# A change to a kernel

A Trainium2 kernel in raw Bass. Each change is traced through the code before it is run; then its result is given, and at the end why.

## The inputs

From the reference program:

~~~python
D_MODEL = 1024
BATCH = 1
SEQ = 512
DEPTH = 1
DEC_BATCH = 8
DEC_SEQ = 16
PAST_LEN = 256
CHUNK = 64
Q_BLOCK = 128
MLSTM_WIDTH = D_MODEL // 2
DIFF_WIDTH = D_MODEL - MLSTM_WIDTH
MLSTM_V_DIM = 128
MLSTM_QK_DIM = MLSTM_V_DIM // 2
N_MLSTM_HEADS = MLSTM_WIDTH // MLSTM_V_DIM
DIFF_V_DIM = 128
DIFF_QK_DIM = DIFF_V_DIM // 2
N_DIFF_HEADS = DIFF_WIDTH // DIFF_V_DIM
ROPE_DIM = DIFF_QK_DIM // 4
ROPE_THETA = 500000.0
D_FF = 2816
N_ADA = 9
NORM_EPS = 1e-6
PROJ_SIZES = (N_MLSTM_HEADS * MLSTM_QK_DIM, N_MLSTM_HEADS * MLSTM_QK_DIM, N_MLSTM_HEADS * MLSTM_V_DIM,
              MLSTM_WIDTH, N_MLSTM_HEADS, N_MLSTM_HEADS,
              N_DIFF_HEADS * 2 * DIFF_QK_DIM, N_DIFF_HEADS * 2 * DIFF_QK_DIM, N_DIFF_HEADS * DIFF_V_DIM)
kernel_name = 'hybrid_mlstm_diffattn_streaming_step'
_drawn_inputs = setup_inputs
def setup_inputs(seed: int = 0) -> dict:
    key = jax.random.key(seed)
    ks = jax.random.split(key, 24)
    f32 = jnp.float32
    def nrm(k, shape, s):
        return jax.random.normal(k, shape, f32) * s
    return {
        'x_prompt': nrm(ks[0], (BATCH, SEQ, D_MODEL), 1.0),
        'x_sample': nrm(ks[1], (DEC_BATCH, DEC_SEQ, D_MODEL), 1.0),
        'cache_k': nrm(ks[2], (DEPTH, DEC_BATCH, PAST_LEN, N_DIFF_HEADS, 2 * DIFF_QK_DIM), 1.0),
        'cache_v': nrm(ks[3], (DEPTH, DEC_BATCH, PAST_LEN, N_DIFF_HEADS, DIFF_V_DIM), 1.0),
        'state_C': nrm(ks[4], (DEPTH, DEC_BATCH, N_MLSTM_HEADS, MLSTM_V_DIM, MLSTM_QK_DIM), 0.3),
        'state_n': nrm(ks[5], (DEPTH, DEC_BATCH, N_MLSTM_HEADS, MLSTM_QK_DIM), 1.0),
        'state_m': nrm(ks[6], (DEPTH, DEC_BATCH, N_MLSTM_HEADS), 0.5),
        'c_prompt': nrm(ks[7], (BATCH, D_MODEL), 1.0),
        'c_sample': nrm(ks[8], (DEC_BATCH, D_MODEL), 1.0),
        'w_ada': nrm(ks[9], (DEPTH, D_MODEL, N_ADA * D_MODEL), D_MODEL ** -0.5),
        'b_ada': nrm(ks[10], (DEPTH, N_ADA * D_MODEL), 0.01),
        'g_norm': 1.0 + nrm(ks[11], (DEPTH, 6, D_MODEL), 0.05),
        'w_ffn1_in': nrm(ks[12], (DEPTH, D_MODEL, 2 * D_FF), D_MODEL ** -0.5),
        'w_ffn1_out': nrm(ks[13], (DEPTH, D_FF, D_MODEL), D_FF ** -0.5),
        'w_in': nrm(ks[14], (DEPTH, D_MODEL, PROJ_WIDTH), D_MODEL ** -0.5),
        'b_igate': nrm(ks[15], (DEPTH, N_MLSTM_HEADS), 0.1),
        'b_fgate': jnp.linspace(3.0, 6.0, N_MLSTM_HEADS, dtype=f32)[None, :] + nrm(ks[16], (DEPTH, N_MLSTM_HEADS), 0.1),
        'g_mlstm': 1.0 + nrm(ks[17], (DEPTH, N_MLSTM_HEADS, MLSTM_V_DIM), 0.05),
        'g_diff': 1.0 + nrm(ks[18], (DEPTH, N_DIFF_HEADS, DIFF_V_DIM), 0.05),
        'lambda_qk': nrm(ks[19], (DEPTH, 4, DIFF_QK_DIM), 0.1),
        'w_out': nrm(ks[20], (DEPTH, D_MODEL, D_MODEL), D_MODEL ** -0.5),
        'w_ffn2_in': nrm(ks[21], (DEPTH, D_MODEL, 2 * D_FF), D_MODEL ** -0.5),
        'w_ffn2_out': nrm(ks[22], (DEPTH, D_FF, D_MODEL), D_FF ** -0.5),
    }
def setup_inputs(seed=0):
    import zlib
    import numpy as np
    out = dict(_drawn_inputs(seed))
    spreads = {}
    factors = {'b_igate': 8.0, 'g_mlstm': 4.234, 'g_diff': 2.87}
    for name, (base, spread) in spreads.items():
        noise = np.random.default_rng([zlib.crc32(name.encode()), seed]).standard_normal(out[name].shape)
        drawn = base * np.exp(spread * noise) if base else spread * noise
        out[name] = __import__('jax').numpy.asarray(drawn.astype(out[name].dtype))
    for name, factor in factors.items():
        out[name] = (out[name] * factor).astype(out[name].dtype)
    return out
~~~

## The kernel

This version passes the check below. Parts that the changes do not touch are left out, as marked.

~~~python
from contextlib import ExitStack
import concourse.bass as bass
from concourse import mybir
P = 128
D = 1024
KT = D // P
SEQ, DB, DS, PAST = 512, 8, 16, 256
TOK = SEQ + DB * DS
NT = TOK // P
NTP = SEQ // P
HALF = TOK // 2
DFF = 2816
# ... lines 13 to 15 left out
HM = HD = 4
DQ, DV = 64, 128
EPS = 1e-6
LAM_INIT = 0.8 - 0.6
SCALE = float(DQ) ** -0.5
# ... lines 21 to 67 left out
def chain(eng, done):
    count = [0]
    def link(ins):
        count[0] += 1
        ins.then_inc(done, 1)
        eng.wait_ge(done, count[0])
        return ins
    return link
# ... lines 76 to 81 left out
AXX = mybir.AxisListType.X
F32 = mybir.dt.float32
F32R = mybir.dt.float32r
KB = 1024
def build(nc, i, o):
    with ExitStack() as ctx:
        base = (nc.sbuf_base + 31) // 32 * 32
        def at(name, off, shape, dt=F32):
            return nc.alloc_sbuf_tensor_at(name, shape, dt, offset=base + off)
        def sem(name):
            return ctx.enter_context(nc.semaphore(name))
        X = at("resid", 0, [P, NT, D])
# ... lines 94 to 99 left out
        FIX = 193 * KB
        CON = at("const", FIX, [P, CW])
        off = FIX + CW * 4
# ... lines 103 to 117 left out
        SCA = fixed("scale_t", [P, KT, NB])
# ... lines 119 to 125 left out
        LS = fixed("lambda_s", [P, 16])
# ... lines 127 to 135 left out
        SIL = at("silu_gate", 2 * HSTEP, [P, TOK])
# ... lines 137 to 141 left out
        ASTH = at("act_hi", 128 * KB, [P, 2, TOK], F32R)
        ASTL = at("act_lo", 133 * KB, [P, 2, TOK], F32R)
        Y = at("y", 108 * KB, [P, NT, D])
        ACTT = at("act_t", 138 * KB, [P, FT, TOK])
        XN = at("x_norm", 138 * KB, [P, NT, D])
        V = at("modulated", 158 * KB, [P, 4, TOK])
        CALL = at("c_all", 138 * KB, [NB, D])
        CSI = at("c_silu", 142 * KB, [NB, D])
# ... lines 150 to 152 left out
        GB = at("gate_rows", 20 * KB, [P, 2, D])
        GATE_BUF = [(GSP, GSS, GB),
                    (at("gate_bc_prompt1", 164 * KB, [P, KT, P]), at("gate_bc_sample1", 168 * KB, [P, KT, P]),
                     at("gate_rows1", 172 * KB, [P, 2, D])),
                    (GSP, GSS, GB)]
        M0 = 108 * KB
        MQG = at("mq_gates", M0, [P, NT, 264]); M0 += 264 * NT * 4
        MK = at("mk", M0, [P, NT, 256]); M0 += 5 * KB
        MQT = at("mq_t", M0, [P, 2, TOK]); M0 += 5 * KB
        MKT = at("mk_t", M0, [P, 2, TOK]); M0 += 5 * KB
        QST = at("mq_scaled_t", M0, [P, 2, SEQ]); M0 += 4 * KB
        MVX = at("mv_ones", M0, [P, NT, HM, DV + 1]); M0 += NT * HM * (DV + 1) * 4 + 16
        OG = at("o_gate", M0, [P, NT, 512]); M0 += 10 * KB
        DV0 = M0
        DVT = at("dv", M0, [P, NT, 512]); M0 += 10 * KB
        DQT = at("dq_t", M0, [P, HD, TOK]); M0 += 10 * KB
        DKT = at("dk_t", M0, [P, HD, TOK]); M0 += 10 * KB
# ... lines 170 to 175 stand in the diff
        N0 = 32 * KB + 512
        ARG = [at("w_arg0", N0, [P, HM, P]), at("w_arg1", 24 * KB, [P, HM, P])]; N0 += 2 * KB
        KBM = [at("k_by_batch0", N0 - 2 * KB, [P, DB, DQ]), at("k_by_batch1", 22 * KB, [P, DB, DQ])]
        ST = at("s_t", N0, [P, HM, P]); N0 += 2 * KB
        KW = at("k_weighted", N0, [P, HM, DQ]); N0 += KB
        CTX = at("state_t", N0, [P, 2, DV + 1]); N0 += 1056
        SC = at("state_c", N0, [P, HM, DB, DQ]); N0 += 8 * KB
        SCT = at("state_ct", N0, [P, DB // 2, HM, DV + 1]); N0 += 8256
        QB = at("q_by_batch", N0, [P, DB, DQ]); N0 += 2 * KB
        NROW = at("state_n_rows", N0 - 2 * KB, [32, P])
        QBT = [at("q_by_batch_t0", N0, [P, DB // 2, P]), at("q_by_batch_t1", 20 * KB, [P, DB // 2, P])]; N0 += 2 * KB
        assert N0 <= 60 * KB, N0
        ROWA, ROWB, ROWI, ROWR = (at(n, DV0 + 2560 * k, [HM, TOK]) for k, n in enumerate(("row_a", "row_b", "row_inter", "row_rows")))
        ROWM = at("row_m", M0 - 2560, [HM, TOK])
        S0 = AROW0
        COLA = at("col_a", S0, [P, NT, HM]); S0 += 96
        COLE = at("col_exp", S0, [P, 3, NT, HM]); S0 += 256
        WSR = at("seg_rows", S0, [HM, 96]); S0 += 384
        WSB = at("seg_bc", S0, [P, 40]); S0 += 160
        WS8 = at("seg_by_batch", S0, [DB, HM]); S0 += 32
        DEN = at("denominators", S0, [P, NT, HM]); S0 += 96
# ... lines 197 to 201 left out
        KC = [at("k_cache0", A0, [P, 2, 512]), at("k_cache1", A0 + 4 * KB, [P, 2, 512]), at("k_cache2", C3, [P, 2, 512])]; A0 += 8 * KB
        VC = [at("v_cache0", A0, [P, 2, 512]), at("v_cache1", A0 + 4 * KB, [P, 2, 512]), at("v_cache2", C3 + 4 * KB, [P, 2, 512])]; A0 += 8 * KB
        KCT = [at("k_cache_t0", A0, [P, HD, PAST]), at("k_cache_t1", 20 * KB, [P, HD, PAST])]; A0 += 4 * KB
        QBD = at("q_blocks", A0, [P, DB, HD, 32]); A0 += 4 * KB
# ... lines 206 to 212 stand in the diff
        B0 = 108 * KB + 264 * NT * 4 + 5 * KB
        PTS = at("probs_s_t", B0, [P, 3, P]); B0 += 1536
        MX = at("max_den", B0, [P, 32]); B0 += 128
        MR = at("combine", B0, [P, P]); B0 += 512
# ... lines 217 to 222 stand in the diff
        ident = CON[:, CI:CI + P]
        small_landed = sem("small_landed")
        x_landed = sem("x_landed")
        c_silu = sem("c_silu")
# ... lines 227 to 279 left out
        g_free = sem("g_free")
# ... lines 281 to 284 left out
        rope_t = sem("rope_t")
# ... lines 286 to 294 left out
        gb_landed = sem("gb_landed")
# ... lines 296 to 326 left out
        g_lam_landed = sem("g_lam_landed")
        p_scores = sem("p_scores")
        p_max = sem("p_max")
        p_exp = sem("p_exp")
        p_comb = sem("p_comb")
# ... lines 332 to 334 left out
        p_copied = sem("p_copied")
        kc_landed = [sem(f"kc_landed{s}") for s in range(3)]
        vc_landed = [sem(f"vc_landed{s}") for s in range(3)]
        poold = sem("pool_chain")
# ... lines 339 to 343 left out
        s_max = sem("s_max")
# ... lines 345 to 401 left out
        def sample_heads(T, k):
            cols = T[:, k:k + 4, SEQ:TOK]
# ... lines 404 to 408 left out
        def _(sp):
# ... lines 410 to 449 left out
            def ffn_out_loads(f):
                for half in range(2):
# ... lines 452 to 463 left out
                    elif half == 0:
# ... lines 465 to 480 left out
            def mixer_loads():
                sp.wait_ge(g_bank, 7 * NT)
                for h in range(HM):
                    sp.dma_start(SC[:, h, :, :], i["state_C"].rearrange("l b h v d -> h v (l b) d")[h]).then_inc(mst_landed, 16)
                nsrc = i["state_n"].rearrange("l b h d -> (l b h) d")
                sp.dma_start(NROW[:, 0:DQ], nsrc).then_inc(mst_landed, 16)
# ... lines 487 to 494 stand in the diff
            sp.dma_start(LAM[:, :, :].rearrange("p a d -> p (a d)"), i["lambda_qk"].rearrange("l a d -> l (a d)").to_broadcast([P, 4 * DQ])).then_inc(g_lam_landed, 16)
            with nc.allow_non_contiguous_dma(reason="a few numbers"):
                sp.dma_start(WSR[:, 0:DB], i["state_m"].rearrange("l b h -> (l h) b")).then_inc(gb_landed, 16)
                sp.dma_start(WSR[:, 8:9], i["b_igate"].rearrange("l h -> h l")).then_inc(gb_landed, 16)
                sp.dma_start(WSR[:, 9:10], i["b_fgate"].rearrange("l h -> h l")).then_inc(gb_landed, 16)
            sp.wait_ge(a_mm, FT + ADA_OUT)
            for s in range(2):
# ... lines 502 to 508 stand in the diff
                    sp.wait_ge(g_hi[s], g)
                    sp.wait_ge(g_lo[s], g)
                    v = grp_view(RAW, s, n)
# ... lines 512 to 520 left out
            def values_load(b):
                sp.dma_start(VC[b % 3][:, :, :], v_cache[:, b, :, :]).then_inc(vc_landed[b % 3], 16)
                sp.dma_start(VN[b % 3][:, :], DVT[b * DS:(b + 1) * DS, NTP, :]).then_inc(vc_landed[b % 3], 16)
            for b in range(3):
                if b == 2:
                    sp.wait_ge(p_tr, NTP * HD)
                    sp.wait_ge(p_o, NTP * HD)
# ... lines 528 to 544 left out
            for t in range(NT):
                sp.wait_ge(x_new, 2 * NT + t + 1)
                dst = o["y_prompt"].rearrange("b (t p) d -> (b t) p d", p=P)[t] if t < NTP else o["y_sample"].rearrange("b s d -> (b s) d")
                sp.dma_start(dst, X[:, t, :]).then_inc(y_out, 16)
            sp.wait_ge(y_out, 16 * NT)
        @block.scalar
        def _(act):
            link = chain(act, actc)
# ... lines 553 to 555 left out
            act.activation(CT[:, :, 0:NB], PS[:, 7, 0:KT * NB].rearrange("p (k b) -> p k b", k=KT), ACT.Copy).then_inc(c_silu, 1)
            def norm_rows(p):
                for t in range(NT):
# ... lines 559 to 562 left out
                    act.activation(XN[:, t, :], X[:, t, :], ACT.Square, accum_out=SS[:, 0, t:t + 1]).then_inc(x_sq, 1)
# ... lines 564 to 566 left out
                for t in range(NT - 2, NT):
                    act.activation(XN[:, t, :], X[:, t, :], ACT.Copy, scale=RS[:, 0, t:t + 1]).then_inc(x_norm, 1)
            act.wait_ge(c_tr, 2)
            norm_rows(0)
            def ada_row(n):
                act.wait_ge(a_mm, n + 1)
                act.wait_ge(a_tr, n)
                act.activation(AROW[:, 1, :], PS[:, 5, 0:ADA_COLS], ACT.Copy).then_inc(a_row, 1)
            def norm(p, between=None):
# ... lines 576 to 594 left out
                for k in range(KT):
                    in_pairs = p == 0 and k % 2 == 0
                    if in_pairs:
# ... lines 598 to 601 left out
                        act.activation(AROW[:, :, :].rearrange("p s n -> p (s n)"), PS[:, 7, :], ACT.Copy).then_inc(e_row, 1)
# ... lines 603 to 606 left out
                    act.activation(modulated(p, k)[:, 0:SEQ], PS[:, 4 + k % 2, :], ACT.Identity, bias=shift[:, k, :],
                                   scale=SCA[:, k, 0:1]).then_inc(v_p, 1)
# ... lines 609 to 613 left out
            def plain_hi(j, f, m):
# ... lines 615 to 617 left out
                act.activation(WHF[:, PLAIN[m][j], :, :], (A11, A12, A21, A22)[j], ACT.Copy).then_inc(w_hi, 1)
# ... lines 619 to 623 left out
            def sums_hi(f, n):
                act.wait_ge(t_sums, 4 * (4 * f + n + 1))
                act.activation(HH[n][:, 3:7, :], TS[n][:, :, :], ACT.Copy).then_inc(h_hi, 1)
            def weight_hi(j, f, r):
# ... lines 628 to 637 left out
                act.activation(WHF[:, j, :, :], W_SOURCE[j], ACT.Copy).then_inc(w_hi, 1)
# ... lines 639 to 641 left out
            def ffn_turn(f, r, ada, weights=True):
# ... lines 643 to 648 left out
                act.activation(P1S[:, :], PS[:, 0, 0:HALF], ACT.Copy).then_inc(f_cp, 1)
# ... lines 650 to 683 left out
            def out_hi(s, t, n):
                act.wait_ge(k_landed[s], 16 * (n + 1))
                act.wait_ge(k_mm[s], n)
                act.activation(WH[:, 0, s * 1024:s * 1024 + 512], RAW[:, 0, s * 1024:s * 1024 + 512], ACT.Copy).then_inc(k_hi[s], 1)
                act.activation(ASTH[:, s, :], ACTT[:, bass.ds(2 * t + s, 1), :].rearrange("p a n -> p (a n)"), ACT.Copy).then_inc(k_hi[s], 1)
            def roots_table():
                act.activation(WARM[:, :], CON[:, CONE:CONE + 1], ACT.Sqrt)
            def gate_evac(r, js):
                for j in js:
                    act.wait_ge(gate_mm, 4 * r + j + 1)
                    act.activation(GATE_BUF[r][2][:, j // 2, 512 * (j % 2):512 * (j % 2) + 512], PS[:, 5 + j % 3, :], ACT.Copy).then_inc(gate_rows, 1)
            def y_squares(r, half, done):
                for t in range(NT):
                    act.wait_ge(*done(t))
                    act.activation(Y[:, t, half * 512:(half + 1) * 512], PS[:, t, :], ACT.Square, accum_out=SS[:, 1 + half, t:t + 1]).then_inc(y_sq, 1)
# ... lines 699 to 742 left out
            def grp_hi(g, s):
                n = 4 * GROUPS[g][2]
                act.wait_ge(g_landed[s], 16 * (g + 2))
                act.activation(WH[:, s, 0:n], RAW[:, s, 0:n], ACT.Copy).then_inc(g_hi[s], 1)
# ... lines 747 to 749 left out
            def evac(g, t, out, cols, func=ACT.Copy, scale=1.0):
                act.wait_ge(g_bank, NT * g + t + 1)
                act.activation(out, cols, func, scale=scale).then_inc(g_free, 1)
            def log_forget():
                act.wait_ge(gates_row, 4)
                link(act.activation(ROWI[:, :], ROWB[:, :], ACT.Abs))
                link(act.activation(ROWI[:, :], ROWI[:, :], ACT.Exp, scale=-1.0))
                act.activation(ROWR[:, :], ROWI[:, :], ACT.Ln, bias=1.0).then_inc(ln_f, 1)
            def gate_columns():
                act.wait_ge(lam_s, 1)
                act.activation(LS[:, 2:4], LS[:, 0:2], ACT.Exp).then_inc(seg_exp, 1)
                act.wait_ge(seg_arg, 1)
                act.activation(WSR[:, 36:48], WSR[:, 24:36], ACT.Exp).then_inc(seg_exp, 1)
                act.wait_ge(cols_tr, 1)
                act.activation(COLA[:, :, :], PS[:, 7, 0:NT * HM].rearrange("p (t h) -> p t h", t=NT), ACT.Copy).then_inc(cols_exp, 1)
                act.activation(COLE[:, :, :, :].rearrange("p a t h -> p (a t h)"), PS[:, 7, NT * HM:4 * NT * HM], ACT.Exp).then_inc(cols_exp, 1)
            for g in range(7):
                if g < 6:
# ... lines 768 to 770 left out
                    act.activation(WH[:, 0, 0:n], RAW[:, 0, 0:n], ACT.Copy).then_inc(g_hi[0], 1)
                if g == 4:
                    gate_columns()
                for t in range(NT):
                    ps = PS[:, t, :]
                    if g == 0:
                        evac(g, t, MQG[:, t, :], ps[:, 0:264])
                    elif g == 1:
                        evac(g, t, MK[:, t, :], ps[:, 0:256], scale=DQ ** -0.5)
                    elif g == 2:
                        evac(g, t, MVX[:, t, :, 0:DV], ps.rearrange("p (h v) -> p h v", h=HM))
                    elif g == 3:
                        evac(g, t, OG[:, t, :], ps, ACT.Sigmoid)
                    elif g in (4, 5):
# ... lines 785 to 789 left out
                        evac(g, t, DQK[:, r % 2, :], ps)
                    else:
                        act.wait_ge(cols_tr, 1)
                        act.wait_ge(rows_ready, 1)
                        evac(g, t, DVT[:, t, :], ps)
                if g < 6:
                    act.wait_ge(g_landed[1], 16 * (g + 3))
                    act.wait_ge(g_bank, NT * (g + 1))
                    act.activation(WH[:, 1, 0:n], RAW[:, 1, 0:n], ACT.Copy).then_inc(g_hi[1], 1)
                if g == 1:
                    log_forget()
            for c in range(NT):
                act.wait_ge(m_arg, c + 1)
                act.activation(ARG[c % 2][:, :, :], ARG[c % 2][:, :, :], ACT.Exp).then_inc(m_exp, 1)
                for pr in {3: (0,), 4: (1, 2, 3)}.get(c, ()):
                    act.wait_ge(st_tr, pr + 1)
                    act.activation(SCT[:, pr, :, 0:DV], PS[:, 7, :].rearrange("p (h v) -> p h v", h=HM), ACT.Copy).then_inc(st_t, 1)
            for h in range(HM):
# ... lines 808 to 810 left out
                act.activation(QBT[h % 2][:, :, :], PS[:, 6 + h % 2, :].rearrange("p (r t) -> p r t", r=DB // 2), ACT.Copy).then_inc(qb_t, 1)
# ... lines 812 to 814 left out
            act.activation(ST[:, 0:2, :], PS[:, 2, 0:2 * P].rearrange("p (j v) -> p j v", j=2), ACT.Copy).then_inc(fin_c, 1)
            def p_evac(n):
                nk = P * (n // HD + 1)
                act.wait_ge(p_tr, n + 1)
                if n >= 2:
                    act.wait_ge(p_o, n - 1)
                act.activation(PTT[:, n % 2, 0:nk], PS[:, 4 + n % 2, 0:nk], ACT.Copy).then_inc(p_t, 1)
# ... lines 822 to 828 stand in the diff
                for h in range(HM):
                    q = act.activation(SQD[:, h, :], T[:, h * DV:(h + 1) * DV], ACT.Square, accum_out=HR[:, a, t, h:h + 1])
                q.then_inc(hd_sq, 1)
            for n in range(NTP * HD):
                nk = P * (n // HD + 1)
                act.wait_ge(p_max, n + 1)
                if n >= 2:
                    act.wait_ge(p_tr, n - 1)
# ... lines 837 to 843 stand in the diff
                    o_evac(n - 2)
                if n < NT:
                    act.wait_ge(m_head, 2 * NT)
                    head_squares(0, n, HHM[:, n, :])
            p_evac(NTP * HD - 1)
            o_evac(NTP * HD - 2)
            o_evac(NTP * HD - 1)
            act.wait_ge(p_copied, NTP)
            def keys_t(b):
# ... lines 853 to 855 left out
                act.activation(KCT[b % 2][:, :, 0:P], PS[:, 6 * (b % 2), :].rearrange("p (h t) -> p h t", h=HD), ACT.Copy).then_inc(s_kta, 1)
            def probs_t(b):
# ... lines 858 to 860 left out
                act.activation(PTS[:, 0:2, :], PS[:, 4, 0:2 * P].rearrange("p (k n) -> p k n", k=2), ACT.Copy).then_inc(s_pt, 1)
                act.activation(PTS[0:DS, 2, :], PS[0:DS, 4, 2 * P:3 * P], ACT.Copy).then_inc(s_pt, 1)
            def out_copy(b):
                act.wait_ge(s_o, b + 1)
                act.activation(OB[:, b, :], PS[:, 5, 0:DV], ACT.Copy)
                act.activation(PS[:, 5, 0:DV], PS[:, 5, 0:DV], ACT.Square, accum_out=HRB[:, b:b + 1]).then_inc(s_ob, 1)
            keys_t(0)
            for b in range(DB):
                if b == NTP + 1:
                    act.wait_ge(hd_ms, 1)
                    act.activation(HR[:, 0, :, :], HR[:, 0, :, :], ACT.Sqrt).then_inc(hd_rstd, 1)
                    act.activation(HR[:, 1, 0:NTP, :], HR[:, 1, 0:NTP, :], ACT.Sqrt, scale=(1.0 - LAM_INIT) ** 2).then_inc(hd_rstd, 1)
                act.wait_ge(s_max, b + 1)
# ... lines 874 to 880 stand in the diff
                if b >= 2:
                    out_copy(b - 2)
                if b:
                    probs_t(b - 1)
                if b < NTP:
                    head_squares(1, b, HDF[:, b, :])
# ... lines 887 to 889 left out
            for k in range(KT):
                if k == 2:
                    act.wait_ge(hd_ms, 2)
                    act.activation(HRB[:, :], HRB[:, :], ACT.Sqrt, scale=(1.0 - LAM_INIT) ** 2).then_inc(hd_rstd, 1)
                act.wait_ge(hh_tr, k + 1)
                if k % 4 == 0:
                    act.activation(sample_heads(HTH, k), sample_transposed(k), ACT.Copy)
                act.activation(HTH[:, k, 0:SEQ], PS[:, 5 + k % 2, :], ACT.Copy).then_inc(hh_hi, 1)
# ... lines 898 to 915 left out
        def _(pe):
# ... lines 917 to 927 left out
            def ada_strips(dst, w):
                for k in range(KT):
                    q = mm(dst(slice(32 * (k % 4), 32 * (k % 4) + 32)), CT[:, k, :], w[:, k, :], k < 4, k >= 4)
# ... lines 931 to 941 left out
            def norm(p, product):
                pe.wait_ge(x_norm, NT * (p + 1))
                for k in range(KT + 3):
                    if k < KT:
# ... lines 946 to 948 left out
                        for t in range(NT):
                            dst = PS[:, 4 + k % 2, t * P:(t + 1) * P] if t < NTP else PS[:, 6 + k % 2, 0:P]
                            q = pe.transpose(dst, XN[:, t, k * P:(k + 1) * P], ident)
# ... lines 952 to 1144 left out
            def project(g, s, t):
# ... lines 1146 to 1149 left out
                if s == 0 and 1 <= g <= 7:
                    pe.wait_ge(g_free, NT * (g - 1) + t + 1)
# ... lines 1152 to 1158 left out
            def rope_transposes(n):
                pe.wait_ge(rope_done, n + 1)
                if n >= 2:
                    pe.wait_ge(rope_t, n - 1)
# ... lines 1163 to 1167 left out
            def gate_transposes():
                pe.wait_ge(g_free, NT)
                for c in range(2):
                    for t in range(NT):
                        dst = PS[0:HM, 5 + c, t * P:(t + 1) * P] if t < NTP else PS[0:HM, 7, c * P:(c + 1) * P]
                        q = pe.transpose(dst, MQG[:, t, 256 + 4 * c:260 + 4 * c], ident)
                q.then_inc(gates_tr, 1)
            def qk_transposes(n):
                pe.wait_ge(g_free, 2 * NT)
# ... lines 1177 to 1179 left out
                for t in range(NTP):
                    src, j, tile = ((MQG, MK)[n // 2], n % 2, t) if n < 4 else ((MQG, MK)[t // 2], t % 2, NTP)
# ... lines 1182 to 1225 left out
            pe.wait_ge(rope_t, 2 * NT)
            pe.wait_ge(g_free, 7 * NT)
# ... lines 1228 to 1302 left out
            for h in range(HM):
# ... lines 1304 to 1308 left out
                mm(PS[:, 6 + h % 2, :], MVX[:, NTP, h, 0:DV], KBM[h % 2][:, :, :]).then_inc(cu_s, 1)
# ... lines 1310 to 1322 left out
            def p_score(n):
                t, h = n // HD, n % HD
                if n >= 2:
                    pe.wait_ge(p_exp, 2 * (n - 1))
# ... lines 1327 to 1329 left out
            def p_transpose(n):
                pe.wait_ge(p_comb, n + 1)
# ... lines 1332 to 1336 left out
            def p_out(n):
                t, h = n // HD, n % HD
                pe.wait_ge(p_t, n + 1)
                if t >= 2 and h == 0:
                    pe.wait_ge(p_copied, t - 1)
# ... lines 1342 to 1354 left out
            pe.wait_ge(p_exp, 2 * last_n)
            pe.wait_ge(p_copied, NTP)
# ... lines 1357 to 1384 left out
            def s_out(b):
# ... lines 1386 to 1389 left out
                for k in range(3):
                    for h in range(HD):
                        rows, cols = slice(32 * h, 32 * h + 32), slice(h * DV, (h + 1) * DV)
# ... lines 1393 to 1424 left out
            for k in range(KT + 2):
# ... lines 1426 to 1433 left out
                if k < KT:
                    src = HHM if k < 4 else HDF
# ... lines 1436 to 1462 left out
        def _(dve):
# ... lines 1464 to 1471 left out
            def inverse_mean(col, squares, count, done):
# ... lines 1473 to 1476 left out
                dve.reciprocal(SS[:, col, :], SS[:, col, :]).then_inc(done, 1)
# ... lines 1478 to 1493 left out
            def norm(p, between=None):
                if p:
                    dve.scalar_tensor_tensor(SCA[:, :, :], mod(3 * p + 1), 1.0, gain(2 * p), ALU.add, ALU.mult).then_inc(sca_ready, 1)
# ... lines 1497 to 1508 left out
                def pair_known(n):
# ... lines 1510 to 1514 left out
                    dve.scalar_tensor_tensor(SCA[:, two, :], mod(1)[:, two, :], 1.0, gain(0)[:, two, :], ALU.add, ALU.mult).then_inc(sca_ready, 1)
                    dve.wait_ge(sca_ready, n + 1)
                for k in range(KT):
# ... lines 1518 to 1530 left out
                    dve.tensor_tensor(v, v, sh, ALU.add).then_inc(v_s, 1)
# ... lines 1532 to 1551 left out
            def add_product(out, bank, other, f, r, product, known=None):
# ... lines 1553 to 1555 left out
                dve.tensor_tensor(out, PS[:, bank, 0:HALF], other[:, :], ALU.add).then_inc(f_up, 1)
            def ffn_act(m, f, r, j):
                cols = slice(j * HALF, (j + 1) * HALF)
# ... lines 1559 to 1612 left out
            def out_lo(s, t, n):
                dve.wait_ge(k_hi[s], 2 * n + 1)
                w = slice(s * 1024, s * 1024 + 512)
# ... lines 1616 to 1618 left out
            def y_gated(r, half):
                for t in range(NT):
# ... lines 1621 to 1623 left out
                    cols = slice(half * 512, (half + 1) * 512)
                    dve.tensor_tensor(Y[:, t, cols], PS[:, t, :], GATE_BUF[r][2][:, t // NTP, cols], ALU.mult).then_inc(y_copied, 1)
# ... lines 1626 to 1650 left out
            def residual(r):
# ... lines 1652 to 1654 left out
                for t in range(NT):
                    if r != 1:
                        dve.wait_ge(x_landed, 32 + 16 * NT * (r // 2) + 16 * (t + 1))
                    dve.scalar_tensor_tensor(X[:, t, :], Y[:, t, :], RS[:, 1, t:t + 1], X[:, t, :], ALU.mult, ALU.add).then_inc(x_new, 1)
# ... lines 1659 to 1675 left out
            def rope(n):
                t = n % NT
                dve.wait_ge(g_free, NT * (4 + n // NT) + t + 1)
                x = DQK[:, n % 2, :].rearrange("p (h a j) -> p h a j", h=2 * HD, j=8)
                tab = CON[:, CROPE + 24 * t:CROPE + 24 * t + 24].rearrange("p (x a j) -> p x a j", x=1, j=8)
                cos, nsin, sin = (tab[:, :, a, :].to_broadcast([P, 2 * HD, 8]) for a in range(3))
                dve.tensor_tensor(R1[:, n % 2, :, 0, :], x[:, :, 0, :], cos, ALU.mult)
                dve.tensor_tensor(R1[:, n % 2, :, 1, :], x[:, :, 1, :], cos, ALU.mult)
                dve.tensor_tensor(R2[:, n % 2, :, 0, :], x[:, :, 1, :], nsin, ALU.mult)
                link(dve.tensor_tensor(R2[:, n % 2, :, 1, :], x[:, :, 0, :], sin, ALU.mult))
                dve.tensor_tensor(x[:, :, 0:2, :], R1[:, n % 2, :, :, :], R2[:, n % 2, :, :, :], ALU.add).then_inc(rope_done, 1)
            def rope_copy(n):
# ... lines 1688 to 1700 stand in the diff
                dve.tensor_scalar(ROWB[:, SEQ:TOK], PS[0:HM, 7, P:2 * P], WSR[:, 9:10], None, ALU.add).then_inc(gates_row, 1)
            def row_chain():
                dve.wait_ge(ln_f, 1)
                dve.wait_ge(gates_row, 4)
# ... lines 1705 to 1707 left out
                def sseg(T):
                    return T[:, SEQ:TOK].rearrange("h (b s) -> h b s", b=DB)
                def col(a, n):
                    return WSR[:, a:a + n].rearrange("h (c s) -> h c s", s=1)
                link(dve.memset(ROWM[:, :], 1.0))
                link(dve.memset(pseg(ROWM)[:, :, 0:1], 0.0))
                link(dve.memset(sseg(ROWM)[:, :, 0:1], 0.0))
                link(dve.tensor_tensor_scan(ROWI[:, :], ROWM[:, :], ROWB[:, :], 0.0, ALU.mult, ALU.add))
# ... lines 1716 to 1718 left out
                link(dve.tensor_copy(ROWB[:, SEQ:TOK], ROWA[:, SEQ:TOK]))
                link(dve.tensor_tensor(sseg(ROWB)[:, :, 0:1], sseg(ROWA)[:, :, 0:1], col(0, DB), ALU.max))
                link(dve.memset(WSR[:, 10:11], 0.0))
                for c in range(NTP):
                    w, e = slice(c * P, (c + 1) * P), (c + 1) * P - 1
                    link(dve.tensor_tensor_scan(ROWM[:, w], ROWR[:, w], ROWA[:, w], WSR[:, 10 + c:11 + c], ALU.add, ALU.max))
                    link(dve.tensor_tensor(WSR[:, 11 + c:12 + c], ROWI[:, e:e + 1], ROWM[:, e:e + 1], ALU.add))
                link(dve.tensor_tensor_scan(ROWM[:, SEQ:TOK], ROWR[:, SEQ:TOK], ROWB[:, SEQ:TOK], 0.0, ALU.add, ALU.max))
                link(dve.tensor_tensor(col(16, DB), sseg(ROWI)[:, :, DS - 1:DS], sseg(ROWM)[:, :, DS - 1:DS], ALU.add))
                dve.tensor_tensor(col(24, NTP), col(10, NTP), pseg(ROWM)[:, :, P - 1:P], ALU.subtract)
                dve.tensor_tensor(col(28, DB), col(0, DB), sseg(ROWM)[:, :, DS - 1:DS], ALU.subtract).then_inc(seg_arg, 1)
                dve.tensor_tensor(pseg(ROWB), pseg(ROWA), pseg(ROWM)[:, :, P - 1:P].to_broadcast([HM, NTP, P]), ALU.subtract)
                dve.tensor_tensor(sseg(ROWB), sseg(ROWA), sseg(ROWM)[:, :, DS - 1:DS].to_broadcast([HM, DB, DS]), ALU.subtract)
                link(dve.scalar_tensor_tensor(ROWR[:, :], ROWI[:, :], -1.0, ROWM[:, :], ALU.mult, ALU.subtract))
                dve.tensor_tensor(pseg(ROWI), col(10, NTP).to_broadcast([HM, NTP, P]), pseg(ROWM), ALU.subtract)
                dve.tensor_tensor(sseg(ROWI), col(0, DB).to_broadcast([HM, DB, DS]), sseg(ROWM), ALU.subtract).then_inc(rows_ready, 1)
            def qk_copy(a):
# ... lines 1736 to 1739 left out
                else:
                    dve.tensor_copy(MQT[:, :, SEQ:TOK], bank[:, 0:2 * P].rearrange("p (j t) -> p j t", j=2))
                    dve.tensor_copy(MKT[:, :, SEQ:TOK], bank[:, 2 * P:4 * P].rearrange("p (j t) -> p j t", j=2)).then_inc(q_t, 1)
            def segment_rows():
                dve.wait_ge(seg_exp, 2)
                dve.tensor_tensor(WSR[:, 48:80].rearrange("p (h b) -> p h b", h=HM), CON[0:HM, CDELTA:CDELTA + HM * DB].rearrange("p (h b) -> p h b", h=HM),
                                  WSR[:, 40:48].rearrange("p (h b) -> p h b", h=1).to_broadcast([HM, HM, DB]), ALU.mult).then_inc(seg_d, 1)
# ... lines 1747 to 1750 left out
            def scale_queries():
# ... lines 1752 to 1757 left out
                dve.tensor_tensor(WB[:, :, :], bmask.rearrange("p (h b) -> p h b", h=1).to_broadcast([P, HM, DB]),
                                  COLE[:, 2, NTP, :].rearrange("p (h b) -> p h b", b=1).to_broadcast([P, HM, DB]), ALU.mult).then_inc(qs_ready, 1)
            def lambda_sums():
                dve.wait_ge(g_lam_landed, 16)
                dve.tensor_tensor(LAM[:, 0, :], LAM[:, 0, :], LAM[:, 1, :], ALU.mult)
                link(dve.tensor_tensor(LAM[:, 2, :], LAM[:, 2, :], LAM[:, 3, :], ALU.mult))
                dve.reduce_sum(LS[:, 0:1], LAM[:, 0, :], AXX)
                dve.reduce_sum(LS[:, 1:2], LAM[:, 2, :], AXX).then_inc(lam_s, 1)
            def lambda_row():
                dve.wait_ge(seg_exp, 1)
                link(dve.scalar_tensor_tensor(LS[:, 4:5], LS[:, 3:4], -LAM_INIT, LS[:, 2:3], ALU.add, ALU.subtract))
                link(dve.scalar_tensor_tensor(LS[:, 5:6], CON[:, CSIGN + 1:CSIGN + 2], LS[:, 4:5], CON[:, CSIGN:CSIGN + 1], ALU.mult, ALU.add))
# ... lines 1770 to 1773 left out
            dve.memset(MVX[:, :, :, DV:DV + 1], 1.0)
# ... lines 1775 to 1809 left out
            def m_arguments(c):
# ... lines 1811 to 1814 left out
                for h in range(HM):
                    q = dve.scalar_tensor_tensor(ARG[c % 2][:, h, :], PS[:, 2 + c % 2, h * P:(h + 1) * P], COLA[:, c, h:h + 1], mask, ALU.add, ALU.add)
# ... lines 1817 to 1823 left out
            for c in range(NT):
# ... lines 1825 to 1828 left out
                if c < NTP:
# ... lines 1830 to 1833 left out
                    for j in range(2):
                        cu = PS[:, 6, 129 * j:129 * j + DV + 1]
                        if c == 0:
                            q = dve.tensor_copy(CTX[:, j, :], cu)
                        else:
                            q = dve.scalar_tensor_tensor(CTX[:, j, :], CTX[:, j, :], WSB[:, 4 * j + c:4 * j + c + 1], cu, ALU.mult, ALU.add)
                    q.then_inc(m_state, 1)
                else:
                    dve.wait_ge(st_tr, 5)
                    for a in range(2):
                        r = slice(64 * a, 64 * a + 64)
                        dve.tensor_copy(SCT[r, :, :, DV:DV + 1], PS[r, 7, 0:32].rearrange("p (r i h w) -> p i r h w", i=2, h=HM, w=1)[:, a, :, :, :]).then_inc(st_n, 1)
                    for h in range(HM):
                        if h:
                            dve.wait_ge(qb_tr, h)
                        dve.tensor_tensor(QB[:, :, :], MQG[:, c, h * DQ:(h + 1) * DQ].rearrange("p (b d) -> p b d", b=1).to_broadcast([P, DB, DQ]),
                                          bmask.rearrange("p (b d) -> p b d", d=1).to_broadcast([P, DB, DQ]), ALU.mult).then_inc(qb_ready, 1)
                for a in range(2):
# ... lines 1852 to 1854 left out
                    link(dve.scalar_tensor_tensor(den, hn[:, :, DV:DV + 1], -1.0, COLE[:, 1, c, a:HM:2].rearrange("p (h v) -> p h v", v=1), ALU.mult, ALU.max))
                    link(dve.tensor_tensor(den, den, hn[:, :, DV:DV + 1], ALU.max))
                    link(dve.reciprocal(den, den))
                    dve.tensor_tensor(HHM[:, c, :].rearrange("p (h v) -> p h v", h=HM)[:, a:HM:2, :], hn[:, :, 0:DV],
                                      den.to_broadcast([P, 2, DV]), ALU.mult).then_inc(m_head, 1)
            def keys_by_batch(h):
# ... lines 1861 to 1864 left out
                dve.tensor_tensor(KBM[h % 2][:, :, :], KW[:, h, :].rearrange("p (b d) -> p b d", b=1).to_broadcast([P, DB, DQ]),
                                  bmask.rearrange("p (b d) -> p b d", d=1).to_broadcast([P, DB, DQ]), ALU.mult).then_inc(kb_ready, 1)
            keys_by_batch(0)
            dve.wait_ge(st_tr, 5)
            link(dve.tensor_tensor(SC[:, :, :, :], SC[:, :, :, :],
                                   WSB[:, 8:40].rearrange("p (h b d) -> p h b d", h=HM, d=1).to_broadcast([P, HM, DB, DQ]), ALU.mult))
            link(dve.tensor_tensor(NNAT[:, :, :], NNAT[:, :, :], WS8[:, :].rearrange("p (h d) -> p h d", d=1).to_broadcast([DB, HM, DQ]), ALU.mult))
            for h in range(HM):
# ... lines 1873 to 1875 left out
                dve.tensor_tensor(SC[:, h, :, :], SC[:, h, :, :], PS[:, 6 + h % 2, :].rearrange("p (b d) -> p b d", b=DB), ALU.add).then_inc(c_new, 1)
            dve.wait_ge(n_mm, 1)
            dve.tensor_tensor(NNAT[:, :, :], NNAT[:, :, :], PS[0:DB, 3, 0:256].rearrange("p (h d) -> p h d", h=HM), ALU.add).then_inc(c_new, 1)
            def p_maxima(n):
                nk, m = P * (n // HD + 1), 8 * (n % 2)
                dve.wait_ge(p_scores, n + 1)
                ps = PS[:, 2 * (n % 2):2 * (n % 2) + 2, 0:nk]
# ... lines 1883 to 1898 stand in the diff
                if n + 1 < last_n:
                    p_maxima(n + 1)
                p_combine(n)
                if n in (4, 6):
                    grp_lo(7, (n - 4) // 2)
            def heads_ms(hr, count):
                dve.wait_ge(hd_sq, count)
                link(dve.tensor_scalar(hr, hr, 1.0 / DV, EPS, ALU.mult, ALU.add))
                dve.reciprocal(hr, hr).then_inc(hd_ms, 1)
            def keys_t(b):
                dve.wait_ge(s_ktr, 2 * b + 2)
                if b >= 2:
# ... lines 1911 to 1917 stand in the diff
            for b in range(DB):
                dve.wait_ge(s_scores, b + 1)
# ... lines 1920 to 1927 stand in the diff
                link(dve.reciprocal(MX[:, m + 3:m + 4], MX[:, m + 2:m + 3]))
                if b:
                    dve.wait_ge(s_ptr, b)
                dve.tensor_scalar(MR[:, :], CON[:, CSEL:CSEL + P], MX[:, m + 3:m + 4], LS[:, 5:6], ALU.mult, ALU.mult).then_inc(s_mr, 1)
# ... lines 1932 to 1940 left out
            for k in range(KT):
                if k == 2:
                    dve.wait_ge(s_ob, DB)
                    link(dve.tensor_scalar(HRB[:, :], HRB[:, :], 1.0 / DV, EPS, ALU.mult, ALU.add))
                    dve.reciprocal(HRB[:, :], HRB[:, :]).then_inc(hd_ms, 1)
# ... lines 1946 to 1948 left out
                    dve.tensor_tensor(OB[:, :, :], OB[:, :, :], HRB[:, :].rearrange("p (b v) -> p b v", v=1).to_broadcast([P, DB, DV]), ALU.mult).then_inc(heads_s, 1)
# ... lines 1950 to 1968 left out
        def _(pool):
            def gate_broadcast(r):
                gp, gs, _ = GATE_BUF[r]
                pool.wait_ge(gate_t, r + 1)
                pool.tensor_copy(gp[:, :, :], GATE[:, :, 0:1].to_broadcast([P, KT, P])).then_inc(gate_bc, 1)
                for k in range(KT):
                    q = pool.tensor_copy(gs[:, k, :].rearrange("p (b s) -> p b s", b=DB),
                                         GATE[:, k, 1:NB].rearrange("p (b s) -> p b s", s=1).to_broadcast([P, DB, DS]))
                q.then_inc(gate_bc, 1)
            def weight_sums(f, r):
# ... lines 1979 to 1981 left out
                pool.tensor_tensor(WS1[:, :, :], A21, A22, ALU.add).then_inc(w_sums, 1)
# ... lines 1983 to 2004 left out
                    token_sums(f, n)
                with pool.Fori(f * REG, (f + 1) * REG) as r:
                    weight_sums(f, r)
# ... lines 2008 to 2013 stand in the diff
            v_out.append(o["v_sample"].rearrange("l b s h d -> (l b s) (h d)"))
            for t in range(NT):
                pool.wait_ge(rope_done, NT + t + 1)
                pool.dma_start(k_out[t], DQK[:, (NT + t) % 2, :]).then_inc(k_sent[(NT + t) % 2], 16)
            for t in range(NT):
                pool.wait_ge(g_free, 6 * NT + t + 1)
# ... lines 2020 to 2028 left out
            with nc.allow_non_contiguous_dma(reason="one column"):
                for j in range(2):
                    pool.dma_start(o["n_prompt"].rearrange("l b (j i) d -> j (l b i d)", i=2)[j].rearrange("(a b) -> a b", b=1), CTX[:, j, DV:DV + 1]).then_inc(st_out, 16)
            pool.wait_ge(c_new, HM)
            for h in range(HM):
                pool.dma_start(o["C_sample"].rearrange("l b h v d -> h v (l b) d")[h], SC[:, h, :, :]).then_inc(st_out, 16)
            pool.wait_ge(c_new, HM + 1)
# ... lines 2036 to 2042 stand in the diff
                    r = slice(64 * c, 64 * c + 64)
# ... lines 2044 to 2060 stand in the diff
                for t in range(NT if a == 0 else NTP):
                    heads4 = T[:, t, :].rearrange("p (h v) -> p h v", h=HM)
                    pool.tensor_tensor(heads4, heads4, HR[:, a, t, :].rearrange("p (h v) -> p h v", v=1).to_broadcast([P, HM, DV]), ALU.mult).then_inc(heads, 1)
            pool.wait_ge(s_scores, DB)
# ... lines 2065 to 2071 left out
_INS = ["x_prompt", "x_sample", "cache_k", "cache_v", "state_C", "state_n", "state_m", "c_prompt", "c_sample",
        "w_ada", "b_ada", "g_norm", "w_ffn1_in", "w_ffn1_out", "w_in", "b_igate", "b_fgate", "g_mlstm", "g_diff",
        "lambda_qk", "w_out", "w_ffn2_in", "w_ffn2_out"]
_OUTS = [("y_prompt", (1, SEQ, D)), ("y_sample", (DB, DS, D)),
         ("k_prompt", (1, 1, SEQ, HD, 2 * DQ)), ("v_prompt", (1, 1, SEQ, HD, DV)),
         ("C_prompt", (1, 1, HM, DV, DQ)), ("n_prompt", (1, 1, HM, DQ)), ("m_prompt", (1, 1, HM)),
         ("k_sample", (1, DB, DS, HD, 2 * DQ)), ("v_sample", (1, DB, DS, HD, DV)),
         ("C_sample", (1, DB, HM, DV, DQ)), ("n_sample", (1, DB, HM, DQ)), ("m_sample", (1, DB, HM))]
# ... lines 2080 to 2096 left out
~~~

## The check

Each version is built for the chip and then run in the instruction-level simulator with its race detector on. The run must end, and the outputs must be finite and agree with the reference within bounds. A version can fail by a data race, a semaphore race, a deadlock, NaN or inf, wrong values, a read of memory that it has not written, or a refusal by the build. The simulator fills memory that was never written with NaN and refuses most reads of bytes that still belong to an earlier tile.

## Change 1, to the kernel above

~~~diff
--- before.py
+++ after.py
@@ -170,6 +170,7 @@
         DQK = at("rope_in", M0, [P, 2, 512])
         R1 = at("rope_cos", M0 + 4 * KB, [P, 2, 2 * HD, 2, 8])
         R2 = at("rope_sin", M0 + 5 * KB, [P, 2, 2 * HD, 2, 8])
+        GHM = at("g_mlstm_rows", M0 + 6 * KB, [P, 512])
         HHM = at("mlstm_heads", M0, [P, NT, 512]); M0 += 10 * KB
         assert M0 <= FIX
         HDF = at("diff_heads", 108 * KB + 264 * NT * 4 + 19 * KB, [P, NT, 512])
@@ -206,7 +207,7 @@
         VN = [at("v_new0", A0, [DS, 512]), at("v_new1", A0 + 2 * KB, [DS, 512]), at("v_new2", 28 * KB, [DS, 512])]; A0 += 4 * KB
         assert A0 <= 60 * KB
         B0 = 108 * KB
-        GH = at("g_heads", B0, [P, D]); B0 += 4 * KB
+        GH = at("g_diff_rows", B0, [P, 512]); B0 += 4 * KB
         OB = at("out_b", B0, [P, DB, DV]); B0 += 4 * KB
         PS_ = at("probs_s", B0, [P, 2, PAST + DS]); B0 += 2 * KB + 128
         assert B0 <= 108 * KB + 264 * NT * 4 + 5 * KB
@@ -217,6 +218,7 @@
         HR = at("head_rstd", B0, [P, 2, NT, HM]); B0 += 160
         HRB = at("head_rstd_s", B0, [P, DB]); B0 += 32
         GHO = at("g_head_rows", B0, [P, DV]); B0 += 512
+        RSUM = at("inverse_sums", B0, [P, NTP * HD, 2]); B0 += NTP * HD * 8
         SQD = at("squares", B0, [P, HM, DV])
         assert B0 + 2 * KB <= C3
         PS = ctx.enter_context(nc.psum_tensor("ps", [P, 8, 512], F32))
@@ -487,8 +489,7 @@
                 sp.dma_start(NROW[:, DQ:P], nsrc).then_inc(mst_landed, 16)
                 sp.dma_start(NNAT[:, :, :].rearrange("b h d -> b (h d)"), i["state_n"].rearrange("l b h d -> (l b) (h d)")).then_inc(mst_landed, 16)
                 sp.wait_ge(n_mm, 1)
-                sp.dma_start(GH[:, 0:512], i["g_mlstm"].rearrange("l h v -> l (h v)").to_broadcast([P, 512])).then_inc(g_lam_landed, 16)
-                sp.dma_start(GH[:, 512:1024], i["g_diff"].rearrange("l h v -> l (h v)").to_broadcast([P, 512])).then_inc(g_lam_landed, 16)
+                sp.dma_start(GH[:, :], i["g_diff"].rearrange("l h v -> l (h v)").to_broadcast([P, 512])).then_inc(g_lam_landed, 16)
                 for h in range(HD):
                     sp.dma_start(GHO[32 * h:32 * h + 32, :], i["g_diff"][:, h, :].to_broadcast([32, DV])).then_inc(g_lam_landed, 16)
             sp.wait_ge(a_mod, FT + ADA_OUT)
@@ -502,7 +503,9 @@
                 sp.wait_ge(k_hi[s], 4 * OUT_TURNS)
                 sp.wait_ge(k_lo[s], 4 * OUT_TURNS)
             for g, (name, c0, n) in enumerate(GROUPS):
-                if g == 8:
+                if g == 1:
+                    sp.dma_start(GHM[:, :], i["g_mlstm"].rearrange("l h v -> l (h v)").to_broadcast([P, 512])).then_inc(gb_landed, 16)
+                elif g == 8:
                     mixer_loads()
                 w = w_in if g < 7 else w_o
                 for s in range(2):
@@ -822,7 +825,10 @@
             def o_evac(n):
                 if n % HD == HD - 1:
                     act.wait_ge(p_o, n + 1)
-                    act.activation(HDF[:, n // HD, :], PS[:, 6 + n // HD % 2, :], ACT.Copy).then_inc(p_copied, 1)
+                    for h in range(HD):
+                        cols = slice(h * DV, (h + 1) * DV)
+                        q = act.activation(HDF[:, n // HD, cols], PS[:, 6 + n // HD % 2, cols], ACT.Copy, scale=RSUM[:, n - HD + 1 + h, 0:1])
+                    q.then_inc(p_copied, 1)
             def head_squares(a, t, T):
                 if t or a:
                     act.wait_ge(hd_sq, NT * a + t)
@@ -837,7 +843,7 @@
                 m = 8 * (n % 2)
                 for c in range(2):
                     act.activation(PR[:, n % 2, c, 0:nk], PS[:, 2 * (n % 2) + c, 0:nk], ACT.Exp, bias=MX[:, m + 2 + c:m + 3 + c],
-                                   scale=SCALE, accum_out=MX[:, m + 4 + c:m + 5 + c]).then_inc(p_exp, 1)
+                                   accum_out=MX[:, m + 4 + c:m + 5 + c]).then_inc(p_exp, 1)
                 if n:
                     p_evac(n - 1)
                 if n > 1:
@@ -874,7 +880,7 @@
                 if b >= 2:
                     act.wait_ge(s_ptr, b - 1)
                 m = 16 + 4 * (b % 2)
-                act.activation(PS_[:, b % 2, :], PS[:, 2 + b % 2, 0:PAST + DS], ACT.Exp, bias=MX[:, m + 1:m + 2], scale=SCALE,
+                act.activation(PS_[:, b % 2, :], PS[:, 2 + b % 2, 0:PAST + DS], ACT.Exp, bias=MX[:, m + 1:m + 2],
                                accum_out=MX[:, m + 2:m + 3]).then_inc(s_exp, 1)
                 if b + 1 < DB:
                     keys_t(b + 1)
@@ -1688,13 +1694,18 @@
                 dve.wait_ge(rope_tr, n + 1)
                 dst = DKT if n >= NT else DQT
                 t = n % NT
-                dve.tensor_copy(dst[:, :, t * P:(t + 1) * P], PS[:, 5 + n % 2, :].rearrange("p (h t) -> p h t", h=HD)).then_inc(rope_t, 1)
+                src = PS[:, 5 + n % 2, :].rearrange("p (h t) -> p h t", h=HD)
+                if n < NT:
+                    q = dve.tensor_scalar(dst[:, :, t * P:(t + 1) * P], src, SCALE, None, ALU.mult)
+                else:
+                    q = dve.tensor_copy(dst[:, :, t * P:(t + 1) * P], src)
+                q.then_inc(rope_t, 1)
             bmask = CON[:, CBM:CBM + DB]
             def per_head(a, t):
                 return COLE[:, a, t, :].rearrange("p (h d) -> p h d", d=1).to_broadcast([P, HM, DQ])
             def gate_rows_in():
                 dve.wait_ge(gates_tr, 1)
-                dve.wait_ge(gb_landed, 16 * 3)
+                dve.wait_ge(gb_landed, 16 * 4)
                 dve.tensor_scalar(ROWA[:, 0:SEQ], PS[0:HM, 5, :], WSR[:, 8:9], None, ALU.add).then_inc(gates_row, 1)
                 dve.tensor_scalar(ROWA[:, SEQ:TOK], PS[0:HM, 7, 0:P], WSR[:, 8:9], None, ALU.add).then_inc(gates_row, 1)
                 dve.tensor_scalar(ROWB[:, 0:SEQ], PS[0:HM, 6, :], WSR[:, 9:10], None, ALU.add).then_inc(gates_row, 1)
@@ -1883,16 +1894,14 @@
                 link(dve.memset(ps[0:64, :, nk - 64:nk], BIG))
                 if n >= 2:
                     dve.wait_ge(p_exp, 2 * (n - 1))
-                link(dve.reduce_max(MX[:, m:m + 2], ps, AXX))
-                dve.tensor_scalar(MX[:, m + 2:m + 4], MX[:, m:m + 2], -SCALE, None, ALU.mult).then_inc(p_max, 1)
+                dve.reduce_max(MX[:, m + 2:m + 4], ps, AXX, negate=True).then_inc(p_max, 1)
             def p_combine(n):
                 nk, m = P * (n // HD + 1), 8 * (n % 2)
                 dve.wait_ge(p_exp, 2 * (n + 1))
-                link(dve.reciprocal(MX[:, m + 6:m + 8], MX[:, m + 4:m + 6]))
-                link(dve.tensor_tensor(MX[:, m + 7:m + 8], MX[:, m + 7:m + 8], LS[:, 4:5], ALU.mult))
+                link(dve.reciprocal(RSUM[:, n, :], MX[:, m + 4:m + 6]))
+                link(dve.tensor_scalar(MX[:, m + 6:m + 7], RSUM[:, n, 1:2], MX[:, m + 4:m + 5], LS[:, 4:5], ALU.mult, ALU.mult))
                 p0, p1 = PR[:, n % 2, 0, 0:nk], PR[:, n % 2, 1, 0:nk]
-                link(dve.tensor_scalar(p0, p0, MX[:, m + 6:m + 7], None, ALU.mult))
-                dve.scalar_tensor_tensor(p0, p1, MX[:, m + 7:m + 8], p0, ALU.mult, ALU.add).then_inc(p_comb, 1)
+                dve.scalar_tensor_tensor(p0, p1, MX[:, m + 6:m + 7], p0, ALU.mult, ALU.add).then_inc(p_comb, 1)
             last_n = NTP * HD
             p_maxima(0)
             for n in range(last_n):
@@ -1911,7 +1920,7 @@
                     dve.wait_ge(s_scores, b - 1)
                 dve.tensor_copy(KCT[b % 2][:, :, P:2 * P], PS[:, 6 * (b % 2) + 1, :].rearrange("p (h t) -> p h t", h=HD)).then_inc(s_ktd, 1)
             def gain_rows(b):
-                dve.wait_ge(g_lam_landed, 16 * 7)
+                dve.wait_ge(g_lam_landed, 16 * 6)
                 dve.wait_ge(s_ob, b + 1)
                 dve.tensor_tensor(OB[:, b, :], OB[:, b, :], GHO[:, :], ALU.mult).then_inc(ob_gain, 1)
             keys_t(0)
@@ -1920,8 +1929,7 @@
                 m = 16 + 4 * (b % 2)
                 if b >= 2:
                     dve.wait_ge(s_exp, b - 1)
-                link(dve.reduce_max(MX[:, m:m + 1], PS[:, 2 + b % 2, 0:PAST + DS], AXX))
-                dve.tensor_scalar(MX[:, m + 1:m + 2], MX[:, m:m + 1], -SCALE, None, ALU.mult).then_inc(s_max, 1)
+                dve.reduce_max(MX[:, m + 1:m + 2], PS[:, 2 + b % 2, 0:PAST + DS], AXX, negate=True).then_inc(s_max, 1)
                 if b + 1 < DB:
                     keys_t(b + 1)
                 dve.wait_ge(s_exp, b + 1)
@@ -2008,6 +2016,12 @@
             pool.wait_ge(e_mm, 3)
             ffn_in(0)
             gate_broadcast(0)
+            link = chain(pool, poold)
+            pool.wait_ge(gb_landed, 16 * 4)
+            for t in range(NT):
+                pool.wait_ge(g_free, 3 * NT + t + 1)
+                q = pool.tensor_tensor(OG[:, t, :], OG[:, t, :], GHM[:, :], ALU.mult)
+            link(q)
             k_out = [o["k_prompt"].rearrange("l b (t p) h d -> p (l b t) (h d)", p=P)[:, t, :] for t in range(NTP)]
             k_out.append(o["k_sample"].rearrange("l b s h d -> (l b s) (h d)"))
             v_out = [o["v_prompt"].rearrange("l b (t p) h d -> p (l b t) (h d)", p=P)[:, t, :] for t in range(NTP)]
@@ -2036,7 +2050,6 @@
             pool.dma_start(o["n_sample"].rearrange("l b h d -> (l b) (h d)"), NNAT[:, :, :].rearrange("b h d -> b (h d)")).then_inc(st_out, 16)
             pool.wait_ge(st_out, 16 * 11)
             pool.wait_ge(c_new, HM)
-            link = chain(pool, poold)
             link(pool.memset(QBD[:, :, :, :], 0.0))
             for h in range(HD):
                 for c in range(2):
@@ -2044,17 +2057,14 @@
                     q = pool.tensor_copy(QBD[r, :, h, 16 * c:16 * c + 16], DQT[r, h, SEQ:TOK].rearrange("p (b q) -> p b q", b=DB))
             q.then_inc(qbd_ready, 1)
             pool.wait_ge(qbd_ready, 1)
-            pool.wait_ge(g_lam_landed, 16 * 7)
-            for t in range(NT):
-                q = pool.tensor_tensor(OG[:, t, :], OG[:, t, :], GH[:, 0:512], ALU.mult)
-            link(q)
+            pool.wait_ge(g_lam_landed, 16 * 6)
             for t in range(NT):
                 pool.wait_ge(hd_sq, t + 1)
                 q = pool.tensor_tensor(HHM[:, t, :], HHM[:, t, :], OG[:, t, :], ALU.mult)
             link(q)
             for t in range(NTP):
                 pool.wait_ge(hd_sq, NT + t + 1)
-                q = pool.tensor_tensor(HDF[:, t, :], HDF[:, t, :], GH[:, 512:1024], ALU.mult)
+                q = pool.tensor_tensor(HDF[:, t, :], HDF[:, t, :], GH[:, :], ALU.mult)
             link(q)
             pool.wait_ge(hd_rstd, 2)
             for a, T in enumerate((HHM, HDF)):
~~~

### Trace

1. The hunks, in order.
   - Allocation: `GHM` (2 KB) at `M0 + 6 * KB`, inside `HHM`; `GH` shrinks to [P, 512]; `RSUM` (128 B) goes in before `SQD`.
   - SP: the g_mlstm load moves to `g == 1`, into `GHM`, counted on `gb_landed`; `g_lam_landed` gets one increment of 16 fewer.
   - ACT: `o_evac` makes four scaled copies from bank 6 or 7; both Exps lose `scale=SCALE`.
   - DVE: `rope_copy` scales `DQT`; `gb_landed` wait 48 to 64; both maxima use `negate=True`; `p_combine` is rewritten; `g_lam_landed` wait 112 to 96.
   - Pool: the `OG` product moves ahead of the k stores, `link` is created earlier, and `GH` is indexed whole.

2. Where does `GHM` lie? From 108 KB = 110592: MQG 5280, then 19 KB, gives 135328; MVX 10336 gives 145664; OG, DVT, DQT and DKT add 40960, giving 186624. DQK is 186624..190720, R1 to 191744, R2 to 192768, and GHM 192768..194816. R1 and R2 are each 2·8·2·8·4 = 1024 B, so they end where GHM begins. HHM ends at 196864, below FIX = 197632. GHM coincides exactly with `HHM[:, 3, :]`.

3. Does the early load overwrite live bytes? ACTT, at 138 KB and 55 KB long if FT is 22, covers this place. Its readers are `out_hi` and the matching low part. Before the group loop SP waits `k_hi[s], 4 * OUT_TURNS` and `k_lo[s], 4 * OUT_TURNS` for both s, and the DMA is issued after that. XN ends at 158 KB, V at 168 KB, and `gate_rows1` at 180 KB; GHM starts at 188.25 KB. The buffers of lines 127 to 152 that are left out are not judged. Every printed one is clear.

4. `gb_landed` now gets three increments of 16 early and one at g == 1: 64. A wait for 48 could be met by a mix of them, since DMA completion is not FIFO. The printed waits are DVE `gate_rows_in` and Pool, both at `16 * 4`. Could the later DMA stall DVE into a cycle? SP issues it right after the g = 0 loads, before the g = 1 waits, so it depends on nothing DVE does in `gate_rows_in`. The total equals the wait, so the count is unambiguous.

5. Pool product. For t = 0 it waits `g_free` ≥ 16, for t = 2 ≥ 18, for t = 4 ≥ 20. ACT's `evac(g, t, ...)` increments once per call in order, so 3·5+t+1 follows the Sigmoid write of `OG[:, t, :]`. GHM is present after `gb_landed` 64. All SBUF, so legal on Pool. Pool has no earlier duty to g ≤ 3 that moved behind these waits, so ACT can reach 20.

6. Does DVE write `HHM[:, 3, :]` while Pool still reads GHM? `link(q)` makes Pool wait for the fifth product before it issues any k store. Each of those stores reads DQK. `HHM[:, 0, :]` and `HHM[:, 1, :]` are DQK's two slots, and ACT refills those slots during g = 5, so the existing `k_sent` ordering has to put the stores before these writes. Lines 785 to 789 and 1775 to 1809, where those waits probably stand, are left out. Given that ordering, the chain products, `poold`, store, `k_sent`, refill or HHM write covers GHM too. The later `HHM * OG` product follows the same `link` on Pool, so it also sees finished OG values.

7. Removed and moved Pool waits: `g_lam_landed` stays, at 96. Increments are lambda 1, `GH` 1, `GHO` 4: 6·16 = 96, the same as in `gain_rows`. `lambda_sums` waits 16 and the rest are issued after `n_mm`, as before. `chain` is built once on `poold` and counts from 0; the old creation line is gone, so counts 1, 2, ... continue through the memset.

8. `RSUM` space. B0 = 115872 + 5120 = 120992; PTS 1536, MX 128, MR 512 give 123168; HR 160, HRB 32, GHO 512 give 123872; RSUM 16·2·4 = 128 gives 124000. The assertion needs 126048 ≤ C3. C3's definition is left out; the old need was 125920. HDF starts at 135328, so an 8 KB pair at C3 fits below it up to 127136. The sum cannot be finished, but growth is 128 B.

9. Old contents under RSUM: MQT is 120992..126112, and RSUM falls in its second half. MX and GHO already lie in MQT. DVE first writes RSUM after `p_exp` 2, which follows `p_scores` 1 from PE; PE's m-phase reads come earlier in that in-order queue.

10. `p_combine` algebra. With sums s0, s1: RSUM = (1/s0, 1/s1). `MX[m+6]` = (1/s1)·s0·LS4, where LS4 is minus lambda. Then p0 = E0 + E1·MX[m+6], and `o_evac` multiplies by 1/s0: E0/s0 − lambda·E1/s1. This equals the old result. Each row's E has maximum 1 and s is between 1 and 512, so nothing overflows. Both dependent small operations sit under `link`, which matters because the Trainium skill, under "VectorE: DVE Perf Modes", says the DRAIN does not make a same-engine read-after-write safe.

11. Is the right reciprocal used in `o_evac`? For n = 3: indices 0..3, head h at `RSUM[:, h, 0:1]`, bank 6, columns 128h. For n = 7: 4..7, bank 7. For n = 15: 12..15, bank 7. Readiness: ACT waits `p_o` n+1; PE's `p_out` waits `p_t` n+1; ACT's `p_evac` waits `p_tr`; PE's transpose waits `p_comb`; DVE increments it after the linked RSUM write. No slot is reused. The increment sits on the fourth copy, and the ScalarE queue is strict FIFO, so `p_copied` remains one per tile. Copy with a [P, 1] scale is already used in `norm_rows`.

12. SCALE. `rope_copy(n)` for n < 5 writes DQT times SCALE; n = 5..9 copies DKT plainly. DQT feeds prompt scores and, through `QBD`, the sample scores. Both Exps drop the scale and both biases become minus the plain maximum. `k_out` reads DQK, which stays unscaled. Could masking weaken? `BIG` and any mask term are no longer divided by 8, so they only push further from the maximum.

13. `reduce_max(..., negate=True)` writes `MX[m+2:m+4]` from [P, 2, nk]: two results into two columns; the sample form is one to one. The preceding memset is linked. WAR against ACT's bias read closes with `p_exp, 2 * (n - 1)` and with `s_exp, b - 1`. Whether the builder takes `negate` is not printed; the Trainium skill does not say. Its meaning, if accepted, is the negated maximum, which is what the bias needs. PSUM input with SBUF output is legal on VectorE.

14. Weighing: no printed line gives a fault. The riskiest access is the GHM read against DVE's write of `HHM[:, 3, :]`, closed by `link(q)` ahead of the k stores. What remains uncertain is C3, the unseen waits and buffers, and the `negate` argument. The forecast is that the version passes.

Verdict before the run: it passes the check (chance of passing: 85 in 100).

### Result

The version read memory that it had not written, or went out of bounds.

~~~text
RuntimeError: Attempt to read data for sbuf tensor g_mlstm_rows_132 (id: 89) accessed memory that's potentially conflicting with
  - row_m_152 (line 90, 
~~~

## Trying a fix

The message, cut after "line 90,", says a read of `g_mlstm_rows` meets bytes of `row_m`. `HHM` runs from 186624 to 196864 and `ROWM` takes its last 2560 bytes from 194304, while `GHM`, at `M0 + 6 * KB`, spans 192768..194816. They share 512 bytes on the first four partitions. SP loads `GHM` at g == 1; `row_chain` then writes `ROWM` after `ln_f` and four `gates_row`, while Pool's `OG` products are reading `GHM` or have yet to. The added `GHM` allocation is the fault. A repair needs 2 KB free of `ROWM` until the fifth product. Only 1536 bytes lie between `R2` and `ROWM`. `R1` and `R2` together give 2 KB, first written in `rope(0)`, provided DVE waits for Pool's link.

~~~diff
--- before.py
+++ after.py
@@ -171,5 +171,5 @@
         R1 = at("rope_cos", M0 + 4 * KB, [P, 2, 2 * HD, 2, 8])
         R2 = at("rope_sin", M0 + 5 * KB, [P, 2, 2 * HD, 2, 8])
-        GHM = at("g_mlstm_rows", M0 + 6 * KB, [P, 512])
+        GHM = at("g_mlstm_rows", M0 + 4 * KB, [P, 512])
         HHM = at("mlstm_heads", M0, [P, NT, 512]); M0 += 10 * KB
         assert M0 <= FIX
@@ -1682,4 +1682,6 @@
             def rope(n):
                 t = n % NT
+                if n == 0:
+                    dve.wait_ge(poold, 1)
                 dve.wait_ge(g_free, NT * (4 + n // NT) + t + 1)
                 x = DQK[:, n % 2, :].rearrange("p (h a j) -> p h a j", h=2 * HD, j=8)
~~~

`GHM` becomes 190720..192768, exactly `R1` plus `R2`, below `ROWM`. The first `poold` increment follows the fifth product, and later ones follow it in the chain, so the wait for 1 is unambiguous. It adds no cycle: `rope(0)` already needs `g_free` 21, more than Pool's 20. Later `HHM` writes also follow on DVE. Remaining risks are left-out buffers on these bytes, the end of the cut message, and faults in softmax or `RSUM` that the stop hid. Chance of passing: 84 in 100.

The patched version passed the check.

The run confirms that `GHM` over `R1` and `R2`, with DVE's wait for `poold` 1, passes the check; the patched version was not run on a chip. The patch cures the fault: the wait is needed, since no other printed line orders the writes of `R1` and `R2` in `rope(0)` after Pool's products; the calls of `rope` stand in lines that are left out. It gives up any overlap of `rope(0)` with Pool's products. The move and the wait were not tested apart.

## Why change 1 failed

The rule comes from the code and the message: bytes loaded under one name may not be overwritten through another between that load and its last read. Before the change nothing printed in this stretch was held across `row_chain`: `GH` lay at 108 KB and was loaded only after `n_mm`, and `HHM` was not yet written. A chip would be harmed too (not run): once the `ROWM` writes have landed, Pool multiplies head 3 of `OG` on partitions 0 to 3 by row-chain values instead of gains.

The trace in hindsight. Step 2 computed the right `GHM` range but compared it only with `DQK`, `R1`, `R2`, `HHM` and `FIX`. Step 3 then declared "Every printed one is clear" after looking at earlier occupants such as ACTT, XN and V. Over all printed buffers that is false: the printed line `ROWM = at("row_m", M0 - 2560, [HM, TOK])` was never evaluated. Step 6 asked only about HHM and named GHM as covered by the chain through the k stores, which says nothing of `row_chain`. Step 5's "GHM is present after `gb_landed` 64" is also false: the load has landed by then, but `ROWM` can overwrite part of it before Pool reads. Step 14 therefore ranked the wrong access as riskiest, and its "no printed line gives a fault" is false.

The value of `M0` at that line is the 196864 that step 2 had already written down as the end of HHM, so one subtraction would have shown the overlap. The printed memset of `ROWM` and Pool's `g_free` wait, which starts at 16, show that the write can come between the load and the read.

To carry over. When a new buffer is placed in a gap of a hand-laid region, evaluate every printed `at(...)` against its byte range, including those placed backwards from a running offset, and check for each overlapping name that none of its writes can land between the new buffer's load and its last read, and that the load overwrites nothing still to be read under that name.
